# A change to a kernel

A Trainium2 kernel in Tile for eight cores. Each change is traced through the code before it is run; then its result is given, and at the end why.

## The inputs

From the reference program:

~~~python
D_MODEL = 1024
BATCH = 1
SEQ = 256
DEPTH = 1
DEC_BATCH = 1
DEC_SEQ = 1024
PAST_LEN = 128
H_RET = 4
DK_RET = 128
DV_RET = 128
RET_CHUNK = 128
H_HG = 4
DK_HG = 128
DV_HG = 128
HG_CHUNK = 64
N_EXPERTS = 16
CAPACITY_FACTOR = 2
D_EXPERT = 2048
ROPE_BASE = 10000.0
NORM_EPS = 1e-6
RET_QK = H_RET * DK_RET
RET_V = H_RET * DV_RET
HG_K = H_HG * DK_HG
HG_V = H_HG * DV_HG
COL_SIZES = [RET_QK, RET_QK, RET_V, RET_V, HG_K, HG_V, HG_K, HG_K, HG_V, D_MODEL, D_MODEL]
D_IN = int(sum(COL_SIZES))
kernel_name = "hybrid_bidir_retention_hgrn2_ec_moe"
_drawn_inputs = setup_float32
def setup_float32(seed: int = 0) -> dict:
    key = jax.random.key(0)
    ks = jax.random.split(key, 24)
    nrm = lambda k, shape, scale: jax.random.normal(k, shape, jnp.float32) * scale
    gain = lambda k, shape: 1.0 + 0.01 * jax.random.normal(k, shape, jnp.float32)
    L, D = DEPTH, D_MODEL
    return {
        "x_prompt": nrm(ks[0], (BATCH, SEQ, D), 1.0),
        "x_sample": nrm(ks[1], (DEC_BATCH, DEC_SEQ, D), 1.0),
        "c_prompt": nrm(ks[2], (BATCH, D), 1.0),
        "c_sample": nrm(ks[3], (DEC_BATCH, D), 1.0),
        "w_ada": nrm(ks[4], (L, D, 6 * D), 0.5 * D ** -0.5),
        "b_ada": nrm(ks[5], (L, 6 * D), 0.01),
        "g_pre1": gain(ks[6], (L, D)),
        "g_post1": gain(ks[7], (L, D)),
        "w_in": nrm(ks[8], (L, D, D_IN), D ** -0.5),
        "gn_ret": gain(ks[9], (L, RET_V)),
        "gn_hg": gain(ks[10], (L, HG_V)),
        "lb_logits": nrm(ks[11], (L + 1, HG_K), 0.5),
        "w_br_ret": nrm(ks[12], (L, RET_V, D), RET_V ** -0.5),
        "w_br_hg": nrm(ks[13], (L, HG_V, D), HG_V ** -0.5),
        "w_out": nrm(ks[14], (L, D, D), D ** -0.5),
        "g_pre2": gain(ks[15], (L, D)),
        "g_post2": gain(ks[16], (L, D)),
        "w_router": nrm(ks[17], (L, D, N_EXPERTS), D ** -0.5),
        "w_gate": nrm(ks[18], (L, N_EXPERTS, D, D_EXPERT), D ** -0.5),
        "w_up": nrm(ks[19], (L, N_EXPERTS, D, D_EXPERT), D ** -0.5),
        "w_down": nrm(ks[20], (L, N_EXPERTS, D_EXPERT, D), D_EXPERT ** -0.5),
    }
def setup_float32(seed=0):
    import zlib
    import numpy as np
    out = dict(_drawn_inputs(seed))
    spreads = {}
    factors = {'g_pre1': 2.843,
     'g_post1': 3.163,
     'gn_ret': 6.272,
     'gn_hg': 5.029,
     'g_pre2': 2.682,
     'g_post2': 8.0}
    for name, (base, spread) in spreads.items():
        noise = np.random.default_rng([zlib.crc32(name.encode()), seed]).standard_normal(out[name].shape)
        drawn = base * np.exp(spread * noise) if base else spread * noise
        out[name] = __import__('jax').numpy.asarray(drawn.astype(out[name].dtype))
    for name, factor in factors.items():
        out[name] = (out[name] * factor).astype(out[name].dtype)
    return out
def setup_inputs():
    return {k: jnp.asarray(v).astype(jnp.bfloat16) for k, v in setup_float32(0).items()}
~~~

## The kernel

This version passes the check below. Parts that the changes do not touch are left out, as marked.

~~~python
import numpy as np
from concourse import mybir, bass, tile
from concourse.kernels.custom_comms.mesh import tile_mesh_reducescatter_device
from concourse.kernels.custom_comms.operand import DstId, remote_transfer
from concourse.libnrt import (
    TRN2_NUM_CORES_PER_NODE,
    PhysicalAddress,
    get_dma_mask_from_physical,
    logical_to_physical_core_id,
)
F32 = mybir.dt.float32
BF = mybir.dt.bfloat16
F16 = mybir.dt.float16
I32 = mybir.dt.int32
I16 = mybir.dt.int16
A = mybir.AluOpType
AF = mybir.ActivationFunctionType
G8 = [list(range(8))]
EPS = 1e-6
NT = 1680
def input_shard_spec():
    e8 = (None, ("core_a", "core_b", "hbm"), None, None)
    return {
        "x_prompt": (None, "hbm", None),
        "x_sample": (None, "hbm", None),
        "w_gate": e8,
        "w_up": e8,
        "w_down": e8,
    }
def _tables():
    tab = np.zeros((8, 128, NT), np.float32)
    inv = 1.0 / (np.float32(10000.0) ** (np.arange(64, dtype=np.float32) / np.float32(64)))
    for pid in range(8):
# ... lines 34 to 37 left out
        T = tab[pid]
# ... lines 39 to 57 left out
    cst = np.zeros((128, 128 + 128 + 64 + 64 + 128 + 2), np.float32)
# ... lines 59 to 67 left out
    for g in range(8):
        R = 2 * (g % 4) + g // 4
# ... lines 70 to 85 left out
def kernel(tc, ins, outs):
# ... lines 87 to 95 left out
    V, S, PE, PO, SP = nc.vector, nc.scalar, nc.tensor, nc.gpsimd, nc.sync
    es = ExitStack()
    def ag(dst, src, pat):
        with tc.collective(replica_groups=G8, shared_outs=[dst], sems=1) as cc:
            inc = cc.remote_dma_broadcast_einops(dst, src, remote_sem=cc.sems[0], repeat=pat)
            cc.wait_inc(cc.sems[0], inc, acquire=[dst])
    def pair(dst, src):
        with tc.collective(replica_groups=G8, shared_outs=[dst], sems=2) as cc:
            passed = cc.remote_sem_update_broadcast(cc.sems[1]).ins
            for arm in tc.SwitchCoreId([mybir.EngineType.Pool], n=4 * TRN2_NUM_CORES_PER_NODE):
                _p2p(cc, arm, arm.logical ^ 1, [(src, dst, 8)])
            cc.wait_inc(cc.sems[0], 8, acquire=[dst])
            cc.wait_inc(cc.sems[1], passed.remote_sem_inc(), acquire=[dst])
    with es:
        per = es.enter_context(tc.tile_pool(name="per", bufs=1))
        ps = es.enter_context(tc.tile_pool(name="ps", bufs=1, space=bass.MemoryType.PSUM))
        w1s, mes, zes = ExitStack(), ExitStack(), ExitStack()
        w1 = w1s.enter_context(tc.tile_pool(name="w1", bufs=1, side="right"))
        wzp = zes.enter_context(tc.tile_pool(name="wzp", bufs=1, side="right"))
        fr = mes.enter_context(tc.tile_pool(name="fr", bufs=1))
        def pst(tag, bufs, shape=(128, 512), dt=F32):
            return ps.tile(list(shape), dt, name=tag, tag=tag, bufs=bufs)
        def psS(shape=(128, 512), dt=F32):
            return pst("s", 3, shape, dt)
        def psP(shape=(128, 512), dt=F32):
            return pst("p", 2, shape, dt)
        def mt(nme, shape=(128, 640), dt=F32, tag=None, bufs=1):
            return fr.tile(list(shape), dt, name=nme, tag=tag or nme, bufs=bufs)
# ... lines 124 to 131 left out
        cst = per.tile([128, 514], F32, name="cst")
        PO.dma_start(out=cst[:], in_=cstd[:, :])
        IDF, ONF = cst[:, 0:128], cst[:, 128:256]
# ... lines 135 to 145 left out
        slot = {"kr": 0, "vr": 1, "ih": 2, "ff": 3, "fb": 4, "qr": 5, "qh": 6, "gr": 7, "gh": 8}
        tab = mt("tab", (128, NT))
        def lw(*nms):
            for nme in nms:
                SP.dma_start(out=wh[:, :, slot[nme], :], in_=wiv[:, :, bass.ds(h * 128 + gcol[nme], 128)])
        lw("ff")
        wz = wzp.tile([128, 8, 2048], BF, name="wz")
        wbr = w1.tile([128, 2, 4, 1024], BF, name="wbr")
        wo = w1.tile([128, 8, 1024], BF, name="wo")
        wr = per.tile([128, 8, 16], BF, name="wr")
        IDB = per.tile([128, 128], BF, name="IDB")
        V.tensor_copy(out=IDB[:], in_=IDF)
        IDH = per.tile([128, 128], F16, name="IDH")
        V.tensor_copy(out=IDH[:], in_=IDF)
        ONB = per.tile([128, 128], BF, name="ONB")
        V.tensor_copy(out=ONB[:], in_=ONF)
        ONS = per.tile([128, 128], BF, name="ONS")
        V.tensor_scalar(out=ONS[:], in0=ONF, scalar1=1.0 / 1024, scalar2=None, op0=A.mult)
        eps = per.tile([128, 1], F32, name="eps")
# ... lines 165 to 167 left out
        vc = per.tile([128, 100], F32, name="vc")
        V.tensor_copy(out=vc[:], in_=pv[:])
# ... lines 170 to 172 left out
        V.tensor_scalar(out=cs[:], in0=cs[:], scalar1=0.5, scalar2=0.5, op0=A.mult, op1=A.add)
        V.tensor_tensor(out=cs[:], in0=cs[:], in1=vc[:, 0:16], op=A.mult)
        ch = mt("ch", (128, 8, 4), F16)
        csv = cs[:].rearrange("p (s k) -> p k s", s=2)
        V.tensor_copy(out=ch[:, :, 0:2], in_=csv)
        V.tensor_tensor(out=ch[:, :, 2:4], in0=csv, in1=ch[:, :, 0:2], op=A.subtract)
        lb = per.tile([128, 4], F32, name="lb")
        V.tensor_tensor(out=lb[:, 3:4], in0=vc[:, 98:99], in1=vc[:, 99:100], op=A.subtract)
        S.activation(out=lb[:, 0:1], in_=lb[:, 3:4], func=AF.Tanh, scale=0.5)
        V.tensor_scalar(out=lb[:, 1:2], in0=lb[:, 0:1], scalar1=-0.25, scalar2=0.25, op0=A.mult, op1=A.add)
        V.tensor_scalar(out=lb[:, 2:3], in0=lb[:, 0:1], scalar1=0.25, scalar2=-0.25, op0=A.mult, op1=A.add)
        V.tensor_scalar(out=lb[:, 3:4], in0=lb[:, 0:1], scalar1=0.25, scalar2=0.75, op0=A.mult, op1=A.add)
        FSC, NFSC, FBI = lb[:, 1:2], lb[:, 2:3], lb[:, 3:4]
        gq = per.tile([128, 2], F32, name="gq")
        V.tensor_scalar(out=gq[:], in0=vc[:, 96:98], scalar1=0.25, scalar2=None, op0=A.mult)
        mods = per.tile([128, 48, 2], F32, name="mods")
        def late_loads(pay):
            dep = pay[0:1, 0, 0:1]
            def ld(out, in_, corner):
                PO.tensor_copy(out=corner, in_=dep)
                SP.dma_start(out=out, in_=in_)
            def lwd(*nms):
                for nme in nms:
                    ld(wh[:, :, slot[nme], :], wiv[:, :, bass.ds(h * 128 + gcol[nme], 128)], wh[0:1, 0, slot[nme], 0:1])
            lwd("fb", "gr", "gh")
            ld(tab[:], tabd[bass.ds(pid, 1), :, :].rearrange("a p n -> (a p) n"), tab[0:1, 0:1])
            lwd("vr", "ih", "kr")
            ld(wa[:, :, 256:768], adv[:, :, bass.ds(pid * 512 + 2048, 512)], wa[0:1, 0, 256:257])
# ... lines 201 to 209 left out
        def modpart(c0, n, m0):
            pm = psP((128, n, 4))
            for j in range(n):
                for k in range(8):
# ... lines 214 to 216 left out
            V.tensor_copy(out=pml[:], in_=pm[:, :, 2:4])
            V.tensor_tensor(out=pay[:], in0=pm[:, :, 0:2], in1=pml[:], op=A.add)
            dst = mt(f"md{n}", (128, 8, n * 2))
            ag(dst[:], pay[:].rearrange("p a b -> p (a b)"), "R p f -> S p R f")
            if n == 2:
                late_loads(pay)
            def take():
                V.tensor_tensor(out=mods[:, m0:m0 + 8 * n, :], in0=dst[:].rearrange("p r (n s) -> p (r n) s", s=2),
                                in1=vc[:, 48 + m0:48 + m0 + 8 * n].unsqueeze(2).to_broadcast([128, 8 * n, 2]), op=A.add)
            return take
        modpart(0, 2, 0)()
        s1 = per.tile([128, 8, 2], F32, name="s1")
        b82 = lambda x: x.unsqueeze(2).to_broadcast([128, 8, 2])
        V.scalar_tensor_tensor(out=s1[:], in0=mods[:, 8:16, :], scalar=1.0, in1=b82(gpre1), op0=A.add, op1=A.mult)
        sh1 = mods[:, 0:8, :]
        ss = mt("ss", (128, 5))
# ... lines 233 to 239 left out
        def rstd_small(dst, src, scale, n):
            S.activation(out=dst, in_=src, func=AF.Sqrt, scale=scale, bias=eps[0:n, :])
            V.reciprocal(out=dst, in_=dst)
# ... lines 243 to 245 left out
        V.tensor_copy(out=rsh[:], in_=rs[:])
        rshf = mt("rshf", (128, 5))
        V.tensor_copy(out=rshf[:], in_=rsh[:])
        rsl = mt("rsl", (128, 5))
        V.tensor_tensor(out=rsl[:], in0=rs[:], in1=rshf[:], op=A.subtract)
        DG = mt("DG", (128, 5, 2, 128), F16, tag="PB")
# ... lines 252 to 257 left out
        for kk in range(2):
            pp = psP((128, 4, 128))
            for k4 in range(4):
                k = kk * 4 + k4
                for i in range(2):
                    PE.matmul(pp[:, k4, :], xt[:, 0, k * 128:k * 128 + 128], DG[:, 0, i, :], start=(i == 0), stop=(i == 1))
            for k4 in range(4):
                k = kk * 4 + k4
                V.tensor_scalar(out=h32[:, k, :], in0=pp[:, k4, :], scalar1=s1[:, k, 0:1], scalar2=sh1[:, k, 0:1], op0=A.mult, op1=A.add)
        V.tensor_copy(out=hT[:, :, 0:128], in_=h32[:])
        V.tensor_tensor(out=hl[:], in0=h32[:], in1=hT[:, :, 0:128], op=A.subtract)
        for k in range(8):
            pq = psS()
            for j in range(4):
                for i in range(2):
# ... lines 273 to 275 left out
            else:
                V.tensor_scalar(out=hT[:, k, 128:640], in0=pq[:], scalar1=s1[:, k, 1:2], scalar2=sh1[:, k, 1:2], op0=A.mult, op1=A.add)
        ho = w1.tile([128, 8, 160], F16, name="ho")
        hol = w1.tile([128, 8, 32], F16, name="hol")
        V.tensor_copy(out=ho[:, :, 0:32], in_=hT[:, :, bass.ds(h * 32, 32)])
        V.tensor_copy(out=ho[:, :, 32:160], in_=hT[:, :, bass.ds(h * 128 + 128, 128)])
        V.tensor_copy(out=hol[:], in_=hl[:, :, bass.ds(h * 32, 32)])
        sz = w1.tile([128, 8, 2, 128], F16, name="sz")
        szp = w1.tile([128, 8, 2, 32], F32, name="szp")
        def zproj(m):
            pz = psS((128, 2, 160))
            for br in range(2):
                c0 = br * 1024 + m * 128
                for k in range(8):
                    w = wz[:, k, c0:c0 + 128]
                    if k == 7:
                        PE.matmul(pz[:, br, 0:32], w, hol[:, k, :], start=False, stop=False)
                    PE.matmul(pz[:, br, :], w, ho[:, k, :], start=(k == 0), stop=(k == 7))
                    if k < 7:
                        PE.matmul(pz[:, br, 0:32], w, hol[:, k, :], start=False, stop=False)
            S.activation(out=sz[:, m], in_=pz[:, :, 32:160], func=AF.Tanh, scale=0.5)
            S.activation(out=szp[:, m], in_=pz[:, :, 0:32], func=AF.Tanh, scale=0.5)
        def proj(nme):
            a, b = psS(), psP((128, 128))
            i = slot[nme]
            for k in range(8):
                w = wh[:, k, i, :]
                PE.matmul(a[:], w, hT[:, k, 128:640], start=(k == 0), stop=(k == 7))
                PE.matmul(b[:], w, hT[:, k, 0:128], start=(k == 0), stop=False)
                PE.matmul(b[:], w, hl[:, k, :], start=False, stop=(k == 7))
            return a, b
        def rot(nme, tag):
            a, b = proj(nme)
            r = mt("r" + nme, tag=tag)
            sw = mt("sw" + nme, tag="sw")
            for (o, src) in ((0, b), (128, a)):
                n = src.shape[-1]
                S.activation(out=sw[0:64, o:o + n], in_=src[64:128, :], func=AF.Copy)
                S.activation(out=sw[64:128, o:o + n], in_=src[0:64, :], func=AF.Copy)
                V.tensor_tensor(out=r[:, o:o + n], in0=src[:], in1=tab[:, o:o + n], op=A.mult)
            PO.tensor_tensor(out=sw[:], in0=sw[:], in1=tab[:, 640:1280], op=A.mult)
            V.tensor_tensor(out=r[:], in0=r[:], in1=sw[:], op=A.add)
            return r
        PP = mt("PP", (128, 2, 641))
        V.memset(PP[:, :, 0:1], 0.0)
        K1, sig, SG = {}, {}, {}
        for nme, sl in (("ff", 1), ("fb", 0)):
# ... lines 323 to 326 left out
            kx = mt("k" + nme)
            PO.tensor_scalar(out=kx[:], in0=sg[:], scalar1=NFSC, scalar2=FSC, op0=A.mult, op1=A.add)
            K1[sl], sig[sl] = kx, sg
        for nme in ("gr", "gh"):
            a, b = proj(nme)
            sg = mt("sg" + nme)
            for (o, src) in ((0, b), (128, a)):
                n = src.shape[-1]
                S.activation(out=sg[:, o:o + n], in_=src[:], func=AF.Tanh, scale=0.5)
                V.scalar_tensor_tensor(out=sg[:, o:o + n], in0=sg[:, o:o + n], scalar=1.0, in1=src[:], op0=A.add, op1=A.mult)
            SG[nme] = sg
        for sl in (1, 0):
            S.activation(out=sig[sl][:], in_=sig[sl][:], func=AF.Ln, scale=FSC, bias=FBI)
            V.tensor_tensor_scan(out=PP[:, sl, 1:641], data0=ONF[:, 0:1].to_broadcast([128, 640]), data1=sig[sl][:],
                                 initial=0.0, op0=A.mult, op1=A.add)
        take2 = modpart(256, 4, 16)
        Vc = mt("Vc", (128, 5, 128))
        In = mt("In", (128, 5, 128))
        VT = mt("VT", (128, 2, 5, 256), tag="wa")
# ... lines 346 to 348 left out
        for j in range(5):
            pn = psS((128, 256))
            for k in range(8):
                w2 = wh[:, k, 1:3, :].rearrange("p a c -> p (a c)")
# ... lines 353 to 357 left out
        V.tensor_scalar(out=vm[:], in0=vm[:], scalar1=1.0 / 128, scalar2=None, op0=A.mult)
        V.tensor_tensor(out=Vc[:], in0=Vc[:], in1=vm[:].unsqueeze(2).to_broadcast([128, 5, 128]), op=A.subtract)
        V.tensor_scalar(out=Vf[:, :, 0:128], in0=Vc[:], scalar1=tab[:, 1672:1673], scalar2=None, op0=A.mult)
        V.tensor_scalar(out=Vf[:, :, 128:256], in0=Vc[:], scalar1=tab[:, 1673:1674], scalar2=None, op0=A.mult)
        kr = rot("kr", "kr")
        e1 = mt("e1", (128, 2, 10))
        e2 = mt("e2", (128, 2, 10))
        gg = mt("gg", (128, 2, 9))
        KH, QE = {}, {}
        for sl in (1, 0):
# ... lines 368 to 370 left out
            V.tensor_tensor(out=d[:].rearrange("p (c i) -> p c i", i=64),
                            in0=Pz[:, sl:sl + 640].rearrange("p (c i) -> p c i", i=64),
                            in1=mid.unsqueeze(2).to_broadcast([128, 10, 64]), op=A.subtract)
            dk = mt(f"dk{sl}")
            sgn = 1.0 if sl == 1 else -1.0
# ... lines 376 to 386 left out
        V.tensor_tensor(out=e1[:], in0=mid2, in1=PP[:, :, 0:640:64], op=A.subtract)
        V.tensor_tensor(out=e2[:], in0=PP[:, :, 64:641:64], in1=mid2, op=A.subtract)
        V.tensor_tensor(out=gg[:], in0=PP[:, :, 96:640:64], in1=PP[:, :, 32:576:64], op=A.subtract)
# ... lines 390 to 399 left out
        E = mt("E", (128, 2, 4, 128))
        KN = mt("KN", (128, 5, 128))
        for j in range(5):
            pk = psP((128, 128))
            PE.transpose(pk[:], kr[:, j * 128:j * 128 + 128], IDF)
            S.activation(out=KN[:, j, :], in_=pk[:], func=AF.Copy)
        Rf = mt("Rf", (128, 5, 128))
        Rb = mt("Rb", (128, 5, 128))
        for j in range(5):
            pk = psP((128, 256))
            PE.matmul(pk[:], KN[:, j, :], Vf[:, j, :], start=True, stop=True)
            S.activation(out=TB[:, j, :], in_=pk[:], func=AF.Copy)
        gC = tab[:, 1674:1675]
        V.tensor_copy(out=E[:, :, 0, :], in_=TB[:, 0, :].rearrange("p (a b) -> p a b", a=2))
        V.tensor_copy(out=Rf[:, 2, :], in_=TB[:, 1, 0:128])
        for j in (2, 3, 4):
            o = Rf[:, j + 1, :] if j < 4 else E[:, 0, 1, :]
            V.scalar_tensor_tensor(out=o, in0=Rf[:, j, :], scalar=gC, in1=TB[:, j, 0:128], op0=A.mult, op1=A.add)
        V.tensor_copy(out=Rb[:, 3, :], in_=TB[:, 4, 128:256])
        for j in (3, 2, 1):
            o = Rb[:, j - 1, :] if j > 1 else E[:, 1, 1, :]
            V.scalar_tensor_tensor(out=o, in0=Rb[:, j, :], scalar=gC, in1=TB[:, j, 128:256], op0=A.mult, op1=A.add)
        SS = mt("SS", (128, 2, 10, 128), tag="xt")
        kn = {}
        for sl in (1, 0):
            kn[sl] = mt(f"kn{sl}", (128, 5, 128))
            for j in range(5):
                pk = psP((128, 128))
                PE.transpose(pk[:], KH[sl][:, j * 128:j * 128 + 128], IDF)
                if j % 2:
                    V.tensor_copy(out=kn[sl][:, j, :], in_=pk[:])
                else:
                    S.activation(out=kn[sl][:, j, :], in_=pk[:], func=AF.Copy)
        TP = [psP((128, 2, 128)) for _ in range(2)]
        TS = {1: [pst("ys", 2, (128, 4, 128)) for _ in range(2)], 0: [psS((128, 4, 128)) for _ in range(2)]}
        tmat = lambda sl, c: TP[c][:, sl, :] if c < 2 else TS[sl][c % 2][:, c // 2 - 1, :]
        for c in range(10):
            r = slice(64 * (c % 2), 64 * (c % 2) + 64)
            for sl in (1, 0):
                c_ = c if sl == 1 else (1 - c if c < 2 else 11 - c)
                r = slice(64 * (c_ % 2), 64 * (c_ % 2) + 64)
                PE.matmul(tmat(sl, c_), kn[sl][r, c_ // 2, :], In[r, c_ // 2, :], start=True, stop=True)
        PH2 = mt("PH2", (128, 5, 64), tag="sigff")
        zz = mt("zz", (128, 32))
        V.memset(zz[:], 0.0)
        pf = pst("yp", 1, (128, 5, 64))
        pb = psP((128, 5, 64))
        def hscores(sl, po):
            for c in range(10):
                b0, n, c0 = 64 * (c % 2), c // 2, c * 64
                kh, qe = KH[sl], QE[sl]
                lo, hi = slice(c0, c0 + 32), slice(c0 + 32, c0 + 64)
                if sl == 1:
                    PE.matmul(po[b0:b0 + 64, n, 32:64], kh[:, c0:c0 + 64], qe[:, hi], start=True, stop=True)
                    PE.matmul(po[b0:b0 + 32, n, 0:32], kh[:, lo], qe[:, lo], start=True, stop=True)
                    PE.matmul(po[b0 + 32:b0 + 64, n, 0:32], kh[:, hi], zz[:], start=True, stop=True)
                else:
                    PE.matmul(po[b0:b0 + 64, n, 0:32], kh[:, c0:c0 + 64], qe[:, lo], start=True, stop=True)
                    PE.matmul(po[b0 + 32:b0 + 64, n, 32:64], kh[:, hi], qe[:, hi], start=True, stop=True)
                    PE.matmul(po[b0:b0 + 32, n, 32:64], kh[:, lo], zz[:], start=True, stop=True)
        hscores(1, pf)
        zproj(0)
        hscores(0, pb)
        zproj(1)
        zproj(2)
        st8 = {}
        for seg, cc_ in (("p", [0, 1]), ("s", list(range(2, 10)))):
            for n in range(len(cc_)):
                for sl in (1, 0):
                    c = cc_[n] if sl == 1 else cc_[-1 - n]
                    pk = tmat(sl, c)
                    U = mt(f"U{sl}", (128, 128), tag=f"U{sl}", bufs=2)
                    if n == 0:
                        V.tensor_copy(out=U[:], in_=pk)
                    else:
                        pc, pU = st8[sl]
                        gi = min(c, pc)
                        V.scalar_tensor_tensor(out=U[:], in0=pU[:], scalar=gg[:, sl, gi:gi + 1], in1=pk, op0=A.mult, op1=A.add)
                        S.activation(out=SS[:, sl, c, :], in_=pU[:], func=AF.Copy, scale=gg[:, sl, gi:gi + 1])
                    st8[sl] = (c, U)
                    if n == len(cc_) - 1:
                        ee = (e2 if sl == 1 else e1)[:, sl, c:c + 1]
                        V.tensor_scalar(out=E[:, 1 - sl, 2 + (seg == "s"), :], in0=U[:], scalar1=ee, scalar2=None, op0=A.mult)
        snd = mt("snd", (128, 512), tag="kn0")
        V.tensor_copy(out=snd[:], in_=E[:, bass.ds(t, 1), :, :].rearrange("p a b c -> p (a b c)"))
        Sin = mt("Sin", (128, 4, 128))
        pair(Sin[:].rearrange("p a b -> p (a b)"), snd[:])
        PB = mt("PB", (128, 5, 128))
        V.memset(PB[:], 0.0)
        mb = lambda o: cst[:, o:o + 64].unsqueeze(1).to_broadcast([128, 5, 64])
        V.tensor_tensor(out=PH2[:], in0=pb[:], in1=mb(320), op=A.mult)
        for b0 in (0, 64):
            bs = slice(b0, b0 + 64)
            V.tensor_tensor(out=PB[bs, :, bs], in0=pf[bs], in1=mb(256)[bs], op=A.mult)
            V.tensor_tensor(out=PB[bs, :, bs], in0=PB[bs, :, bs], in1=PH2[bs], op=A.add)
        PT = mt("PT", (128, 5, 128), tag="sw")
        pp = psS()
        pp0 = psP((128, 128))
        for j in range(5):
            o = pp0[:] if j == 0 else pp[:, (j - 1) * 128:j * 128]
            PE.matmul(o, kr[:, j * 128:j * 128 + 128], qr[:, j * 128:j * 128 + 128], start=True, stop=True)
        V.tensor_tensor(out=PT[:, 0, :], in0=pp0[:], in1=tab[:, 1280:1408], op=A.mult)
        V.tensor_tensor(out=PT[:, 1:5, :], in0=pp[:].rearrange("p (a b) -> p a b", a=4),
                        in1=tab[:, 1280:1408].unsqueeze(1).to_broadcast([128, 4, 128]), op=A.mult)
        zproj(3)
        zproj(4)
        QBF = mt("QBF", (128, 2, 640), tag="wa")
        QC = mt("QC", tag="KN")
        t5 = lambda o: tab[:, o:o + 128].unsqueeze(1).to_broadcast([128, 5, 128])
        v5 = lambda x: x.rearrange("p (a b) -> p a b", a=5)
        V.tensor_tensor(out=v5(QBF[:, 1, :]), in0=v5(qr[:]), in1=t5(1408), op=A.mult)
        V.tensor_tensor(out=v5(QBF[:, 0, :]), in0=v5(qr[:]), in1=t5(1536), op=A.mult)
        V.tensor_tensor(out=v5(QC[:]), in0=v5(QBF[:, bass.ds(t, 1), :].rearrange("p a b -> p (a b)")),
                        in1=tab[:, 1664:1669].unsqueeze(2).to_broadcast([128, 5, 128]), op=A.mult)
        QCH = mt("QCH", tag="kn1")
        PPf = PP[:].rearrange("p a b -> p (a b)")
        rf = mt("rf", (128, 2))
        V.tensor_copy(out=rf[:, 0:1], in_=PPf[:, bass.ds(t * 513 + 128, 1)])
        V.tensor_copy(out=rf[:, 1:2], in_=PPf[:, bass.ds(t * 129 + 640, 1)])
        V.tensor_scalar(out=rf[:], in0=rf[:], scalar1=tab[:, 1676:1677], scalar2=None, op0=A.mult)
        V.tensor_copy(out=QCH[:], in_=PPf[:, bass.ds(t * 642, 640)])
        S.activation(out=QCH[:, 0:128], in_=QCH[:, 0:128], func=AF.Exp, scale=tab[:, 1675:1676], bias=rf[:, 0:1])
        S.activation(out=QCH[:, 128:640], in_=QCH[:, 128:640], func=AF.Exp, scale=tab[:, 1675:1676], bias=rf[:, 1:2])
        V.tensor_tensor(out=QCH[:], in0=QCH[:], in1=qh[:], op=A.mult)
        xo = mt("xo", (128, 2, 1024), BF, tag="wh")
        SP.dma_start(out=xo[:, 0, :], in_=ins["x_sample"][0, bass.ds(h * 128, 128), :])
        SP.dma_start(out=xo[0:32, 1, :], in_=ins["x_prompt"][0, bass.ds(h * 32, 32), :])
        x1 = per.tile([128, 8, 160], F32, name="x1")
        pxs = psP((128, 8, 128), BF)
        pxp = psP((128, 8, 32), BF)
        for k in range(8):
            PE.transpose(pxs[:, k, :], xo[:, 0, k * 128:k * 128 + 128], IDB[:])
            PE.transpose(pxp[:, k, :], xo[0:32, 1, k * 128:k * 128 + 128], IDB[0:32, 0:32])
        S.activation(out=x1[:, :, 32:160], in_=pxs[:], func=AF.Copy)
        S.activation(out=x1[:, :, 0:32], in_=pxp[:], func=AF.Copy)
        take2()
        gp1 = per.tile([128, 8, 2], F32, name="gp1")
        V.tensor_tensor(out=gp1[:], in0=mods[:, 16:24, :], in1=b82(gpost1), op=A.mult)
        s2 = per.tile([128, 8, 2], F32, name="s2")
        V.scalar_tensor_tensor(out=s2[:], in0=mods[:, 32:40, :], scalar=1.0, in1=b82(gpre2), op0=A.add, op1=A.mult)
        gv = per.tile([128, 3, 8, 2], F16, name="gv")
        V.tensor_tensor(out=gv[:, 0], in0=mods[:, 40:48, :], in1=b82(gpost2), op=A.mult)
        V.tensor_copy(out=gv[:, 1], in_=mods[:, 24:32, :])
        V.tensor_tensor(out=gv[:, 2], in0=mods[:, 24:32, :], in1=gv[:, 1], op=A.subtract)
        wrs = per.tile([128, 2, 8, 16], F32, name="wrs")
        shw = per.tile([128, 2, 16], F32, name="shw")
        for s_ in range(2):
            V.scalar_tensor_tensor(out=wrs[:, 1 - s_], in0=wr[:], scalar=-1.0, in1=s2[:, :, s_:s_ + 1].to_broadcast([128, 8, 16]), op0=A.mult, op1=A.mult)
            px = psP((128, 16))
            for k in range(8):
                for i in (1, 2):
                    PE.matmul(px[:], gv[:, i, k, s_:s_ + 1].to_broadcast([128, 128]), wr[:, k, :], start=(k == 0 and i == 1), stop=(k == 7 and i == 2))
            V.tensor_scalar(out=shw[:, 1 - s_, :], in0=px[:], scalar1=-1.0, scalar2=None, op0=A.mult)
        yrs = pst("ys", 2)
        yhs = pst("ys", 2)
        yp = pst("yp", 1, (128, 256))
        yro = lambda j: yp[:, 0:128] if j == 0 else yrs[:, (j - 1) * 128:j * 128]
        yho = lambda j: yp[:, 128:256] if j == 0 else yhs[:, (j - 1) * 128:j * 128]
        for j in range(5):
            o, qs = yro(j), slice(j * 128, j * 128 + 128)
            PE.matmul(o, Vc[:, j, :], PT[:, j, :], start=True, stop=False)
            if j >= 2:
                PE.matmul(o, Rf[:, j, :], QBF[:, 1, qs], start=False, stop=False)
            if 1 <= j <= 3:
                PE.matmul(o, Rb[:, j, :], QBF[:, 0, qs], start=False, stop=False)
            PE.matmul(o, Sin[:, 0 if j == 0 else 1, :], QC[:, qs], start=False, stop=True)
        for n in range(5):
            o = yho(n)
            PE.matmul(o, In[:, n, :], PB[:, n, :], start=True, stop=False)
            for c in (2 * n, 2 * n + 1):
                qs = slice(c * 64, c * 64 + 64)
                oc = o[:, (c % 2) * 64:(c % 2) * 64 + 64]
                if c not in (0, 2):
                    PE.matmul(oc, SS[:, 1, c, :], QE[1][:, qs], start=False, stop=False)
                if c not in (1, 9):
                    PE.matmul(oc, SS[:, 0, c, :], QE[0][:, qs], start=False, stop=False)
            PE.matmul(o, Sin[:, 2 if n == 0 else 3, :], QCH[:, n * 128:n * 128 + 128], start=False, stop=True)
        yb = mt("yb", (128, 8, 384), F16, tag="wh")
        PO.memset(yb[:], 0.0)
        ybv = yb[:].rearrange("p (h t) f -> p t h f", t=2)[:, bass.ds(t, 1), :, :].rearrange("p a h f -> p (a h) f")
        RT = mt("RT", (128, 10))
        for m, (ys, po, nme) in enumerate(((yrs, 0, "gr"), (yhs, 128, "gh"))):
            sq = mt(f"sq{m}", (128, 640), BF, tag=("sigff", "sigfb")[m])
            S.activation(out=sq[:, 0:128], in_=yp[:, po:po + 128], func=AF.Square)
            S.activation(out=sq[:, 128:640], in_=ys[:], func=AF.Square)
            pr = psP((128, 5))
            for j in range(5):
                PE.matmul(pr[:, j:j + 1], sq[:, j * 128:j * 128 + 128], ONB[:, 0:1], start=True, stop=True)
            S.activation(out=RT[:, 5 * m:5 * m + 5], in_=pr[:], func=AF.Sqrt, scale=1.0 / 128, bias=eps[:])
            V.reciprocal(out=RT[:, 5 * m:5 * m + 5], in_=RT[:, 5 * m:5 * m + 5])
            sg = SG[nme]
            V.scalar_tensor_tensor(out=sg[:, 0:128], in0=sg[:, 0:128], scalar=gq[:, m:m + 1], in1=yp[:, po:po + 128], op0=A.mult, op1=A.mult)
            V.scalar_tensor_tensor(out=sg[:, 128:640], in0=sg[:, 128:640], scalar=gq[:, m:m + 1], in1=ys[:], op0=A.mult, op1=A.mult)
        for m, nme in enumerate(("gr", "gh")):
            pr = psS()
            pr0 = psP((128, 128))
            for j in range(5):
                o = pr0[:] if j == 0 else pr[:, (j - 1) * 128:j * 128]
                PE.matmul(o, RT[:, 5 * m + j:5 * m + j + 1].to_broadcast([128, 128]), IDF, start=True, stop=True)
            sg = SG[nme]
            h4 = lambda x: x.rearrange("p (h f) -> p h f", h=4)
            V.tensor_tensor(out=sg[:, 0:128], in0=sg[:, 0:128], in1=pr0[:], op=A.mult)
            yhi = mt(f"yhi{m}", (128, 128), F16, tag=f"U{m}", bufs=2)
            V.tensor_copy(out=yhi[:], in_=sg[:, 0:128])
            V.tensor_copy(out=ybv[:, :, m * 160:m * 160 + 32], in_=h4(yhi[:]))
            V.tensor_tensor(out=ybv[:, :, 320 + m * 32:352 + m * 32], in0=h4(sg[:, 0:128]), in1=h4(yhi[:]), op=A.subtract)
            V.tensor_tensor(out=ybv[:, :, m * 160 + 32:m * 160 + 160], in0=h4(sg[:, 128:640]), in1=h4(pr[:]), op=A.mult)
        yr = mt("yr", (128, 8, 384), F16, tag="xt")
        with tc.collective(replica_groups=G8, shared_outs=[yr[:]], sems=1) as cc:
            inc = cc.remote_dma_broadcast_einops(yr[:], yb[:], remote_sem=cc.sems[0], rearrange="R p S f -> S p R f")
            cc.wait_inc(cc.sems[0], inc, acquire=[yr[:]])
        for m in range(5, 8):
            zproj(m)
        zes.close()
        yop = w1s.enter_context(tc.tile_pool(name="yop", bufs=1, side="right"))
        yo = yop.tile([128, 4, 384], F16, name="yo")
        V.tensor_copy(out=yo[:], in_=yr[:].rearrange("p (h t) f -> p t h f", t=2)[:, bass.ds(t, 1), :, :].rearrange("p a h f -> p (a h) f"))
        mes.close()
        ma = es.enter_context(tc.tile_pool(name="ma", bufs=1))
        x1n = ma.tile([128, 2, 1024], F32, name="x1n")
        gp2n = ma.tile([128, 2, 1024], F16, name="gp2n")
        chunks = {}
        def load_chunk(pool, tag, e, kind, q, dep=None):
            tl = pool.tile([128, 4096], BF, name=f"{kind}{e}{q}", tag=tag, bufs=1)
            if dep is not None:
                PO.tensor_copy(out=tl[0:1, 0:1], in_=dep)
            if kind == "d":
                v = tl[:].rearrange("p (k c) -> p k c", k=4)
                src = ins["w_down"][0, e].rearrange("(k p) c -> p k c", p=128)[:, q * 4:q * 4 + 4, :]
            else:
                v = tl[:].rearrange("p (k c) -> p k c", k=8)
                src = ins["w_gate" if kind == "g" else "w_up"][0, e].rearrange("(k p) c -> p k c", p=128)[:, :, q * 512:q * 512 + 512]
            SP.dma_start(out=v, in_=src)
            chunks[(e, kind, q)] = v
        rp = es.enter_context(tc.tile_pool(name="rp", bufs=1))
        rid = rp.tile([128, 1280], F16, name="rid")
        S.dma_start(out=rid[:], in_=ridd[:, :].to_broadcast([128, 1280]))
        bes = ExitStack()
        bp = bes.enter_context(tc.tile_pool(name="bp", bufs=1))
# ... lines 639 to 641 left out
        mg = bp.tile([128, 8, 160], F16, name="mg")
        mgl = bp.tile([128, 8, 32], F16, name="mgl")
        mp = bp.tile([128, 8, 32], F32, name="mp")
        for m in range(8):
            pbk = psS((128, 2, 160))
            for br in range(2):
                for k in range(4):
# ... lines 649 to 654 left out
            gm = bp.tile([128, 2, 160], F32, name="gm", tag="gm", bufs=2)
            V.scalar_tensor_tensor(out=gm[:, :, 32:160], in0=sz[:, m], scalar=1.0, in1=pbk[:, :, 32:160], op0=A.add, op1=A.mult)
            V.scalar_tensor_tensor(out=gm[:, :, 0:32], in0=szp[:, m], scalar=1.0, in1=pbk[:, :, 0:32], op0=A.add, op1=A.mult)
            V.tensor_tensor(out=mg[:, m, :], in0=gm[:, 0, :], in1=gm[:, 1, :], op=A.add)
            PO.tensor_tensor(out=mp[:, m, :], in0=gm[:, 0, 0:32], in1=gm[:, 1, 0:32], op=A.add)
            PO.tensor_tensor(out=mgl[:, m, :], in0=mp[:, m, :], in1=mg[:, m, 0:32], op=A.subtract)
        def rows(i, dst, ss_=(0, 1)):
            for s_ in ss_:
                for k2 in range(2):
                    px = psS()
                    for k4 in range(4):
                        PE.matmul(px[:, k4 * 128:k4 * 128 + 128], gv[:, i, k2 * 4 + k4, s_:s_ + 1].to_broadcast([128, 128]), IDH[:], start=True, stop=True)
                    S.activation(out=dst[:, 1 - s_, k2 * 512:k2 * 512 + 512], in_=px[:], func=AF.Copy)
        zs = bp.tile([128, 8, 160], F32, name="zs")
        sq = bp.tile([128, 8, 160], BF, name="sq")
        pms = psP((128, 2))
        SEG = ((0, slice(0, 32)), (1, slice(32, 160)))
        for m in range(8):
            pz = psS((128, 160))
            for k in range(8):
                w = wo[:, k, m * 128:m * 128 + 128]
# ... lines 676 to 683 left out
        LH = (slice(32, 160), slice(0, 128))
# ... lines 685 to 687 left out
        sh2n = bp.tile([128, 2, 1024], F16, name="sh2n")
        w1s.close()
        r2p = es.enter_context(tc.tile_pool(name="r2p", bufs=1, side="right"))
        r1 = bp.tile([128, 2], F32, name="r1")
        S.activation(out=r1[:], in_=pms[:], func=AF.Sqrt, bias=eps[:])
        V.reciprocal(out=r1[:], in_=r1[:])
        rows(1, sh2n, (0,))
        pr1 = psP((128, 160))
        PE.matmul(pr1[:, 32:160], r1[:, 0:1].to_broadcast([128, 128]), IDF, start=True, stop=True)
        PE.matmul(pr1[:, 0:32], r1[0:32, 1:2].to_broadcast([32, 128]), cst[0:32, 0:32], start=True, stop=True)
        rows(1, sh2n, (1,))
        x1h = bp.tile([128, 8, 160], F16, name="x1h")
        pss = pst("ys", 2, (128, 2, 17))
        psl = pst("ys", 2, (128, 2, 16))
        for k4 in range(4):
            kk = slice(2 * k4, 2 * k4 + 2)
            V.tensor_tensor(out=zs[:, kk, :], in0=zs[:, kk, :], in1=pr1[:].unsqueeze(1).to_broadcast([128, 2, 160]), op=A.mult)
            V.tensor_tensor(out=x1[:, kk, :], in0=x1[:, kk, :], in1=zs[:, kk, :], op=A.add)
            S.activation(out=sq[:, kk, :], in_=x1[:, kk, :], func=AF.Square)
            for s_, c_ in SEG:
                n = c_.stop - c_.start
                PO.tensor_tensor(out=x1h[:, kk, c_], in0=x1[:, kk, c_], in1=s2[:, kk, s_:s_ + 1].to_broadcast([128, 2, n]), op=A.mult)
            for k in range(2 * k4, 2 * k4 + 2):
                for i in range(2):
                    PE.matmul((pss, psl)[i][:, i, 0:16], x1[:, k, LH[i]], wrs[:, i, k, :], start=(k == 0), stop=(k == 7))
        af = per.tile([128, 2, 16], F32, name="af")
        h2n = bp.tile([128, 2, 1056], I16, name="h2n")
        sm = bp.tile([128, 4, 2], F32, name="sm")
        lg = bp.tile([128, 2, 16], F32, name="lg")
        psq = psP((128, 2))
        for i in range(2):
            for k in range(8):
                PE.matmul(psq[:, i:i + 1], sq[:, k, LH[i]], ONS[:, 0:1], start=(k == 0), stop=(k == 7))
        r2, mnl, sme = (sm[:, q, :] for q in range(3))
        b16 = lambda x: x.unsqueeze(2).to_broadcast([128, 2, 16])
        S.activation(out=r2, in_=psq[:], func=AF.Sqrt, bias=eps[:])
        S.activation(out=sm[:, 3, 0:1], in_=eps[:], func=AF.Exp)
        V.reciprocal(out=r2, in_=r2)
        for i, p in enumerate((pss, psl)):
            V.scalar_tensor_tensor(out=lg[:, i, :], in0=p[:, i, 0:16], scalar=sm[:, 0, i:i + 1], in1=shw[:, i, :], op0=A.mult, op1=A.add)
        V.tensor_reduce(out=mnl, in_=lg[:], axis=mybir.AxisListType.X, op=A.min)
        V.tensor_tensor(out=lg[:], in0=lg[:], in1=b16(mnl), op=A.subtract)
        S.activation(out=lg[:], in_=lg[:], func=AF.Exp, scale=-1.0)
        S.activation(out=sm[:, 3, 0:1], in_=eps[:], func=AF.Silu)
        V.tensor_reduce(out=sme, in_=lg[:], axis=mybir.AxisListType.X, op=A.add)
        V.reciprocal(out=sme, in_=sme)
        V.tensor_tensor(out=af[:], in0=lg[:], in1=b16(sme), op=A.mult)
        afa = per.tile([128, 8, 32], F32, name="afa")
        ag(afa[:], af[:].rearrange("p a b -> p (a b)"), "R p f -> S p R f")
        hall = nc.dram_tensor("hall", [1024, 1056], I16)
        halp = nc.dram_tensor("halp", [256, 1056], I16)
        pn = [psS((128, 1024), F16) for _ in range(2)]
        def h2rows(i):
            s_, c_ = SEG[1 - i]
            n = c_.stop - c_.start
            V.scalar_tensor_tensor(out=h2n[0:n, i, 0:1024].bitcast(BF), in0=pn[i][0:n, :], scalar=sm[0:n, 0, i:i + 1], in1=sh2n[0:n, i, :], op0=A.mult, op1=A.add)
            V.tensor_copy(out=h2n[0:n, i, 1024:1056].bitcast(F32), in_=af[0:n, i, :])
        for i in range(2):
# ... lines 746 to 750 left out
        ams = rp.tile([128, 8, 2], F32, name="ams")
        amp = rp.tile([128, 2, 2], F32, name="amp")
        afv = afa[:].rearrange("p (h t) c -> p t h c", t=2)
        V.tensor_copy(out=ams[:].rearrange("p (t h) c -> p t h c", t=2), in_=afv[:, :, :, bass.ds(pid * 2, 2)])
# ... lines 755 to 761 left out
        for q in range(2):
            load_chunk(r2p, f"r{q}", 0, "d", q, ams[0:1, 0, 0:1].bitcast(BF)[:, 0:1])
        IOT, IOT32 = cst[:, 512:513], cst[:, 513:514]
        junk = rp.tile([128, 1024], BF, name="junk")
        cnt = rp.tile([128, 8], F32, name="cnt")
        cnh = rp.tile([128, 8], F16, name="cnh")
        TID = rp.tile([128, 128], F32, name="TID")
        V.tensor_scalar(out=TID[:], in0=cst[:, 384:512], scalar1=1e-37, scalar2=None, op0=A.mult)
        PTs = [rp.tile([128, 1024], BF, name=f"PTs{j}") for j in range(2)]
        PTp = rp.tile([64, 256], BF, name="PTp")
        idx = rp.tile([128, 2, 3], F32, name="idx")
        idi = rp.tile([128, 2, 2], I32, name="idi")
        gat = rp.tile([128, 2, 2], F32, name="gat")
        xe = []
        def rank(j):
            row = rp.tile([128, 1280], F32, name="row", tag="row", bufs=1)
            pr = psS((128, 256))
            for g in range(2):
                PE.matmul(pr[:, g * 128:g * 128 + 128], amp[:, g, j:j + 1].to_broadcast([128, 128]), IDF, start=True, stop=True)
            S.activation(out=row[:, 1024:1280], in_=pr[:], func=AF.Copy)
            for half in range(2):
                pr = psS()
                for g4 in range(4):
                    PE.matmul(pr[:, g4 * 128:g4 * 128 + 128], ams[:, half * 4 + g4, j:j + 1].to_broadcast([128, 128]), IDF, start=True, stop=True)
                S.activation(out=row[:, half * 512:half * 512 + 512], in_=pr[:], func=AF.Copy)
            yield "rows"
            rk0, rk1 = pst("ys", 2), pst("ys", 2)
            rkp = psP((128, 256))
            def ranks(nt, a, o, c0_, blk):
                def close(g, cmp):
                    w = (nt - g) * 128
                    if g < nt - 1:
                        S.activation(out=junk[:, 128:w], in_=cmp[:, 128:w], func=AF.Identity, scale=-1.0, bias=ONF[:, 0:1], accum_out=cnt[:, c0_ + g:c0_ + g + 1])
                    for b0 in range(g // 4 * 4, nt, 4):
                        b, e = max(b0, g), min(b0 + 4, nt)
                        PE.matmul(blk(b, e), ONB[:], cmp[:, (b - g) * 128:(e - g) * 128], start=(g == 0), stop=False)
                prev = None
                for g in range(nt):
# ... lines 800 to 802 left out
                    prev = cmp = rp.tile([128, 1024], BF, name="cmp", tag="cmp", bufs=3)
# ... lines 804 to 812 left out
                for g in range(nt - 1):
                    PE.matmul(blk(g, g + 1), cnh[:, c0_ + g:c0_ + g + 1].to_broadcast([128, 128]), IDH[:], start=False, stop=(g % 4 == 3 or g == nt - 2))
            pj = slice(32 * j, 32 * j + 32)
            jkk = rp.tile([128, 512], F32, name="jkk", tag="jkk", bufs=1)
            xg = rp.tile([128, 1056], I16, name=f"xg{j}", tag="xg", bufs=1)
            xgp = rp.tile([32, 1056], I16, name=f"xgp{j}", tag="xgp", bufs=1)
            pg = ranks(2, amp, 1024, 0, lambda b, e: rkp[:, b * 128:e * 128])
            sg = ranks(8, ams, 0, 1, lambda b, e: (rk0, rk1)[b // 4][:, b % 4 * 128:b % 4 * 128 + (e - b) * 128])
            for it in (pg, pg, sg, pg, sg, pg, sg):
                next(it)
# ... lines 823 to 831 left out
            for q, rk in ((0, rk0), (1, rk1)):
                V.scalar_tensor_tensor(out=jkk[:], in0=rk[:], scalar=IOT, in1=rid[:, q * 512:q * 512 + 512], op0=A.is_equal, op1=A.mult, accum_out=idx[:, j, q:q + 1])
                yield
            V.tensor_tensor(out=idi[:, j, 0:1], in0=idx[:, j, 0:1], in1=idx[:, j, 1:2], op=A.add)
            PO.indirect_dma_start(xg[:], None, hall[:, :], bass.IndirectOffsetOnAxis(ap=idi[:, j, 0:1], axis=0))
            for q, rk in ((0, rk0), (1, rk1)):
# ... lines 838 to 841 left out
            if j == 1:
                yield
                yield
            px = psS((128, 8, 128), BF)
            pq = psP((128, 8, 32), BF)
            for k in range(8):
                PE.transpose(pq[:, k, :], xgp[:, k * 128:k * 128 + 128].bitcast(BF), IDB[0:32, 0:32])
            for k in range(8):
                PE.transpose(px[:, k, :], xg[:, k * 128:k * 128 + 128].bitcast(BF), IDB[:])
            xe_ = rp.tile([128, 8, 160], BF, name=f"xe{j}")
# ... lines 852 to 878 left out
        mo = es.enter_context(tc.tile_pool(name="mo", bufs=1))
# ... lines 880 to 888 left out
        yes = [mo.tile([128, 1024], BF, name=f"yes{j}") for j in range(2)]
        yep = mo.tile([64, 1024], BF, name="yep")
        act = mo.tile([128, 16, 160], BF, name="act")
        yT = mo.tile([128, 8, 160], BF, name="yT")
        CH = ((0, 512), (512, 256), (768, 256))
        xch = []
        fin = {}
        def combine(dh):
# ... lines 897 to 909 left out
            for q in range(ns):
                pc = pst("ys", 2, (128, nb, dn))
                for b in range(nb):
                    R = q * nb + b
# ... lines 914 to 926 left out
        r3 = mo.tile([128, 2, 4], F32, name="rms3")
        rr = mo.tile([128, 2], F32, name="rr")
        jf = mo.tile([128, 2, 1024], F32, name="jf")
        jq = mo.tile([128, 512], BF, name="jq")
        def finish(a, i, n):
            ds_ = slice(a * 512, a * 512 + 512)
            V.scalar_tensor_tensor(out=fo[a][0:n, i, :], in0=jf[0:n, i, ds_], scalar=rr[0:n, i:i + 1], in1=x1n[0:n, i, ds_], op0=A.mult, op1=A.add)
# ... lines 934 to 948 left out
        def down(j, m):
            pd = psS((128, 160))
            for f in range(16):
                PE.matmul(pd[:], chunks[(j, "d", f // 4)][:, f % 4, m * 128:m * 128 + 128], act[:, f, :], start=(f == 0), stop=(f == 15))
            S.activation(out=yT[:, m, :], in_=pd[:], func=AF.Copy)
        def natural(j, dh):
            d0, dn = CH[dh]
            nm, ds_ = dn // 128, slice(d0, d0 + dn)
            pj = slice(32 * j, 32 * j + 32)
            pt = psS((128, dn), BF)
            pt2 = psS((64, dn), BF)
            for m in range(nm):
                PE.transpose(pt2[pj, m * 128:m * 128 + 128], yT[:, d0 // 128 + m, 128:160], IDB[:])
            for m in range(nm):
                PE.transpose(pt[:, m * 128:m * 128 + 128], yT[:, d0 // 128 + m, 0:128], IDB[:])
            V.tensor_scalar(out=yep[pj, ds_], in0=pt2[pj, :], scalar1=gat[pj, j, 1:2], scalar2=None, op0=A.mult)
            V.tensor_scalar(out=yes[j][:, ds_], in0=pt[:], scalar1=gat[:, j, 0:1], scalar2=None, op0=A.mult)
        V.memset(r3[:], 0.0)
        for j in range(2):
# ... lines 968 to 970 left out
            for f in range(16):
# ... lines 972 to 976 left out
                sl_ = mo.tile([128, 160], F32, name="sl", tag="sl", bufs=2)
# ... lines 978 to 989 left out
        fs = [ma.tile([128, 8, 512], BF, name=f"fs{a}", tag=f"c{a}", bufs=1) for a in range(2)]
        fp = [ma.tile([32, 8, 512], BF, name=f"fp{a}", tag=f"c{2 + a}", bufs=1) for a in range(2)]
        for x in fs + fp:
            PO.memset(x[:], 0.0)
        xt = [(r2p if i < 6 else mo).tile([(128, 32)[i % 2], 8 if i < 4 else 16, 512 if i < 4 else 256], BF, name=f"xt{i}", tag=f"r{i}", bufs=1) for i in range(8)]
# ... lines 995 to 1011 left out
        fo = [ma.tile([128, 2, 512], BF, name=f"fo{a}", tag=f"c{4 + a}", bufs=1) for a in range(2)]
        V.tensor_tensor(out=r3[:, :, 3], in0=r3[:, :, 0], in1=r3[:, :, 1], op=A.add)
        V.tensor_scalar(out=r3[:, :, 3], in0=r3[:, :, 3], scalar1=1.0 / 1024, scalar2=EPS, op0=A.mult, op1=A.add)
# ... lines 1015 to 1031 left out
~~~

## The check

Each version is built for the chip and then run in the instruction-level simulator with its race detector on. The run must end, and the outputs must be finite and agree with the reference within bounds. A version can fail by a data race, a semaphore race, a deadlock, NaN or inf, wrong values, a read of memory that it has not written, or a refusal by the build. The simulator fills memory that was never written with NaN and refuses most reads of bytes that still belong to an earlier tile. Tile gives a tile its slot at its first write; tiles of one tag take their slots in the order in which the code first writes them, while other ready work may be reordered; a deadlock over slots is found when the kernel is built.

## Change 1, to the kernel above

~~~diff
--- before.py
+++ after.py
@@ -440,11 +440,10 @@
                 r = slice(64 * (c_ % 2), 64 * (c_ % 2) + 64)
                 PE.matmul(tmat(sl, c_), kn[sl][r, c_ // 2, :], In[r, c_ // 2, :], start=True, stop=True)
         PH2 = mt("PH2", (128, 5, 64), tag="sigff")
-        zz = mt("zz", (128, 32))
-        V.memset(zz[:], 0.0)
         pf = pst("yp", 1, (128, 5, 64))
         pb = psP((128, 5, 64))
         def hscores(sl, po):
+            V.memset(po[:], 0.0)
             for c in range(10):
                 b0, n, c0 = 64 * (c % 2), c // 2, c * 64
                 kh, qe = KH[sl], QE[sl]
@@ -452,16 +451,11 @@
                 if sl == 1:
                     PE.matmul(po[b0:b0 + 64, n, 32:64], kh[:, c0:c0 + 64], qe[:, hi], start=True, stop=True)
                     PE.matmul(po[b0:b0 + 32, n, 0:32], kh[:, lo], qe[:, lo], start=True, stop=True)
-                    PE.matmul(po[b0 + 32:b0 + 64, n, 0:32], kh[:, hi], zz[:], start=True, stop=True)
                 else:
                     PE.matmul(po[b0:b0 + 64, n, 0:32], kh[:, c0:c0 + 64], qe[:, lo], start=True, stop=True)
                     PE.matmul(po[b0 + 32:b0 + 64, n, 32:64], kh[:, hi], qe[:, hi], start=True, stop=True)
-                    PE.matmul(po[b0:b0 + 32, n, 32:64], kh[:, lo], zz[:], start=True, stop=True)
         hscores(1, pf)
-        zproj(0)
         hscores(0, pb)
-        zproj(1)
-        zproj(2)
         st8 = {}
         for seg, cc_ in (("p", [0, 1]), ("s", list(range(2, 10)))):
             for n in range(len(cc_)):
@@ -484,25 +478,14 @@
         V.tensor_copy(out=snd[:], in_=E[:, bass.ds(t, 1), :, :].rearrange("p a b c -> p (a b c)"))
         Sin = mt("Sin", (128, 4, 128))
         pair(Sin[:].rearrange("p a b -> p (a b)"), snd[:])
-        PB = mt("PB", (128, 5, 128))
-        V.memset(PB[:], 0.0)
-        mb = lambda o: cst[:, o:o + 64].unsqueeze(1).to_broadcast([128, 5, 64])
-        V.tensor_tensor(out=PH2[:], in0=pb[:], in1=mb(320), op=A.mult)
-        for b0 in (0, 64):
-            bs = slice(b0, b0 + 64)
-            V.tensor_tensor(out=PB[bs, :, bs], in0=pf[bs], in1=mb(256)[bs], op=A.mult)
-            V.tensor_tensor(out=PB[bs, :, bs], in0=PB[bs, :, bs], in1=PH2[bs], op=A.add)
-        PT = mt("PT", (128, 5, 128), tag="sw")
         pp = psS()
         pp0 = psP((128, 128))
         for j in range(5):
             o = pp0[:] if j == 0 else pp[:, (j - 1) * 128:j * 128]
             PE.matmul(o, kr[:, j * 128:j * 128 + 128], qr[:, j * 128:j * 128 + 128], start=True, stop=True)
-        V.tensor_tensor(out=PT[:, 0, :], in0=pp0[:], in1=tab[:, 1280:1408], op=A.mult)
-        V.tensor_tensor(out=PT[:, 1:5, :], in0=pp[:].rearrange("p (a b) -> p a b", a=4),
-                        in1=tab[:, 1280:1408].unsqueeze(1).to_broadcast([128, 4, 128]), op=A.mult)
-        zproj(3)
-        zproj(4)
+        zproj(0)
+        zproj(1)
+        zproj(2)
         QBF = mt("QBF", (128, 2, 640), tag="wa")
         QC = mt("QC", tag="KN")
         t5 = lambda o: tab[:, o:o + 128].unsqueeze(1).to_broadcast([128, 5, 128])
@@ -521,6 +504,18 @@
         S.activation(out=QCH[:, 0:128], in_=QCH[:, 0:128], func=AF.Exp, scale=tab[:, 1675:1676], bias=rf[:, 0:1])
         S.activation(out=QCH[:, 128:640], in_=QCH[:, 128:640], func=AF.Exp, scale=tab[:, 1675:1676], bias=rf[:, 1:2])
         V.tensor_tensor(out=QCH[:], in0=QCH[:], in1=qh[:], op=A.mult)
+        PT = mt("PT", (128, 5, 128), tag="sw")
+        V.tensor_tensor(out=PT[:, 0, :], in0=pp0[:], in1=tab[:, 1280:1408], op=A.mult)
+        V.tensor_tensor(out=PT[:, 1:5, :], in0=pp[:].rearrange("p (a b) -> p a b", a=4),
+                        in1=tab[:, 1280:1408].unsqueeze(1).to_broadcast([128, 4, 128]), op=A.mult)
+        PB = mt("PB", (128, 5, 128))
+        V.memset(PB[:], 0.0)
+        mb = lambda o: cst[:, o:o + 64].unsqueeze(1).to_broadcast([128, 5, 64])
+        V.tensor_tensor(out=PH2[:], in0=pb[:], in1=mb(320), op=A.mult)
+        for b0 in (0, 64):
+            bs = slice(b0, b0 + 64)
+            V.tensor_tensor(out=PB[bs, :, bs], in0=pf[bs], in1=mb(256)[bs], op=A.mult)
+            V.tensor_tensor(out=PB[bs, :, bs], in0=PB[bs, :, bs], in1=PH2[bs], op=A.add)
         xo = mt("xo", (128, 2, 1024), BF, tag="wh")
         SP.dma_start(out=xo[:, 0, :], in_=ins["x_sample"][0, bass.ds(h * 128, 128), :])
         SP.dma_start(out=xo[0:32, 1, :], in_=ins["x_prompt"][0, bass.ds(h * 32, 32), :])
@@ -608,7 +603,7 @@
         with tc.collective(replica_groups=G8, shared_outs=[yr[:]], sems=1) as cc:
             inc = cc.remote_dma_broadcast_einops(yr[:], yb[:], remote_sem=cc.sems[0], rearrange="R p S f -> S p R f")
             cc.wait_inc(cc.sems[0], inc, acquire=[yr[:]])
-        for m in range(5, 8):
+        for m in range(3, 8):
             zproj(m)
         zes.close()
         yop = w1s.enter_context(tc.tile_pool(name="yop", bufs=1, side="right"))
~~~

### Trace

1. The hunks, in order.
 - (a) `zz` and its memset go. `hscores` now begins with `V.memset(po[:], 0.0)` (`pf`: tag "yp"; `pb`: tag "p").
 - (b) The two `zz[:]` matmuls go, and `zproj(0..2)` leave this place (tag "s").
 - (c) The PB and PT blocks are cut. `pp` ("s") and `pp0` ("p") now precede `zproj(0..2)`, and `zproj(3)`, `zproj(4)` are cut.
 - (d) PT (tag "sw"), then PB with PH2, are inserted after the QCH multiply.
 - (e) The loop after the collective becomes `range(3, 8)`.

2. Does every read element of `pf` and `pb` have a writer? For sl=1, c=0: b0=0, n=0; the matmuls write partitions 0:64 columns 32:64 and partitions 0:32 columns 0:32. Partitions 32:64, columns 0:32 keep the memset. For c=5: b0=64, n=2; partitions 96:128, columns 0:32 are left. For c=9: b0=64, n=4; the same corner. For sl=0 the remaining corner is `b0:b0+32`, columns 32:64. The memset covers all of (128,5,64), so every corner holds 0.0, the value the `zz` product gave.

3. Does a later `start=True` destroy those zeros? Each matmul clears has_written bits over its bank and quadrants. The Trainium skill's PSUM page says only bits are cleared, and bytes not written keep their data and stay readable by VectorE. Every product here is a single start-and-stop matmul, so nothing accumulates on cleared bits; outputs start at quadrant boundaries and span 32 or 64 partitions, leaving no inactive partitions in a written quadrant. The zeros survive.

4. Is the memset legal and ordered? The destination is F32 in PSUM, a 4-byte write from VectorE, which is allowed. It and the matmuls go through the same tile `po`, with overlapping bytes, so Tile puts a semaphore between V and PE. The later V reads of `pf[bs]` and `pb[:]` are likewise ordered after PE. Two live tiles do not share a bank, so no collision arises.

5. Can the memset of `pb` block its own engine? Tag "p" has 2 slots, filled by `TP[0]`, `TP[1]`. The memset, first write of `pb`, needs `TP[0]` or `TP[1]` freed. The readers of `TP[0]` are V instructions written later: segment "p" n=0, sl=1, c=0 copies it; n=1, sl=0, c=0 reads it through `scalar_tensor_tensor`. An in-order V queue in code order would hang. The slot is assigned at the first write, though, and other ready work may move ahead.

6. Are those readers ready without `pb`? `U` has `bufs=2` per sl, so n=0 and n=1 fit in two slots. Inputs are `TP`, written by PE before `hscores`, and `gg`, already computed. The `E` write uses `e1`, `e2`. None reads `pb`, `pf` or anything from `zproj`. Nor is any of them a first write in tag "p". They can run before the memset, free `TP[0]`, and release it; no dependency cycle exists.

7. Does `pp0` close a cycle? It takes the tag's other slot; the readers of `TP[1]` are sl=0 n=0 and sl=1 n=1 in the same set. `pb` and `pp0` are then held until PB and PT, after QCH. `pxs` is the next "p" tile, written after both blocks. Nothing in QBF, QC or QCH asks for tag "p".

8. Tag "s": `TS[0]` takes two slots, `pp` the third. `zproj(0)`, the middle `zproj(1)` and the last `zproj(2)` need slots freed by the scan's reads of `TS[0]`; those need only V, S and SBUF. `pp` stays until PT, leaving two slots for the three projections, each drained by two `S.activation` calls. No cycle.

9. Tag "yp" has one slot: `pf` is held until PB, and `yp` is first written by the `yro(0)` matmul, after PB, which it needs no earlier. The "ys" tiles are unaffected.

10. Moved SBUF tiles: PT on "sw" has no printed other user between its old and new place. PH2 on "sigff" is still before `sq0`. PB and PT are written before their first PE reads. QCH on "kn1" and QC on "KN" do not depend on the moved blocks. Space shrinks by `zz`.

11. Do all eight projections run? 0..2, then 3..7; each `sz[:, m]`, `szp[:, m]` is written once, before the gm loop. `wz` is read before `zes.close()`; `ho`, `hol`, `sz` live in `w1`, closed later. The yr collective shares no bytes with them.

12. Weighing: the riskiest access is `V.memset(po[:], 0.0)` on `pb`, waiting for V readers written below it. The copy `V.tensor_copy(out=U[:], in_=pk)` and its n=1 successor are ready independently, and that closes it under the reordering rule. The values match the old zero products. A pass is forecast, with the remaining doubt on that slot wait.

Verdict before the run: it passes the check (chance of passing: 83 in 100).

### Result

The version deadlocked.

~~~text
concourse.bass_interp.DeadlockException: Deadlock detected!
Tile p_863 (needed by I-885, InstMemset from kernel.py::446) is waiting for a slot of tag 'p' (without tag= or offset=, a tile's tag is its name) of pool 'ps' (bufs=2); all of that tag's slots are held by p_835, p_836.
If the tiles on a line above must be live at the same time, raise bufs= for their tag or give some of them another tag.
Core 0, ins I-886, InstMatmult from kernel.py::455 deadlocked waiting for instruction I-885, InstMemset from kernel.py::446 to complete in instruction I-886
Core 0, ins I-887, InstMatmult from kernel.py::456 deadlocked waiting for instruction I-885, InstMemset from kernel.py::446 to complete in instruction I-887
Core 0, ins I-887, InstMatmult from kernel.py::456 deadlocked waiting for instruction I-886, InstMatmult from kernel.py::455 to start in instruction I-887
Core 0, ins I-888, InstMatmult from kernel.py::455 deadlocked waiting for instruction I-885, InstMemset from kernel.py::446 to complete in instruction I-888
Core 0, ins I-888, InstMatmult from kernel.py::455 deadlocked waiting for instruction I-887, InstMatmult from kernel.py::456 to start in instruction I-888
Core 0, ins I-888, InstMatmult from kernel.py::455 deadlocked waiting for instruction I-886, InstMatmult from kernel.py::455 to start in instruction I-888
Core 0, ins I-889, InstMatmult from kernel.py::456 deadlocked waiting for instruction I-885, InstMemset from kernel.py::446 to complete in instruction I-889
Core 0, ins I-889, InstMatmult from kernel.py::456 deadlocked waiting for instruction I-886, InstMatmult from kernel.py::455 to start in instruction I-889
Core 0, ins I-889, InstMatmult from kernel.py::456 deadlocked waiting for instruction I-887, InstMatmult from kernels/ti
~~~

## Trying a fix

The message, cut at its end, says that memset I-885 needs p_863 (`pb`) while p_835 and p_836 (`TP[0]`, `TP[1]`) hold both slots of tag "p". I-886 to I-889 are the matmuls behind it. Step 5 saw the hang; step 6 wrongly let later V work pass. The new `V.memset(po[:], 0.0)` moved `pb`'s first write from PE to V. All readers of `TP` are V instructions written below it: two copies at n=0 and two `scalar_tensor_tensor` at n=1 of segment "p". They stay behind the waiting memset. A repair must put that memset after these readers. Moving the second `hscores` call below the scan keeps the change's zero fill. `pf` has its own slot of tag "yp", so its call may stay.

~~~diff
--- before.py
+++ after.py
@@ -456,5 +456,4 @@
                     PE.matmul(po[b0 + 32:b0 + 64, n, 32:64], kh[:, hi], qe[:, hi], start=True, stop=True)
         hscores(1, pf)
-        hscores(0, pb)
         st8 = {}
         for seg, cc_ in (("p", [0, 1]), ("s", list(range(2, 10)))):
@@ -475,4 +474,5 @@
                         ee = (e2 if sl == 1 else e1)[:, sl, c:c + 1]
                         V.tensor_scalar(out=E[:, 1 - sl, 2 + (seg == "s"), :], in0=U[:], scalar1=ee, scalar2=None, op0=A.mult)
+        hscores(0, pb)
         snd = mt("snd", (128, 512), tag="kn0")
         V.tensor_copy(out=snd[:], in_=E[:, bass.ds(t, 1), :, :].rearrange("p a b c -> p (a b c)"))
~~~

All four V reads of `TP` now precede the memset of `pb`, and the scan needs nothing from `pb`. `pb` still comes before `pp0` in tag "p", and `pp0` takes the other freed slot. Tag "s" then serves `pp` and three projections after the scan has read `TS[0]`. The remaining risk is another V or PE wait exposed by the late PT and PB blocks; their inputs are all issued earlier, so a pass is likely. Chance of passing: 86 in 100.

The patched version passed the check.

The run confirms that the build no longer stops once the second `hscores` call stands below the scan; the patched version was not run on a chip. The patch cures the fault, but it writes the memset and matmuls of `pb` below segment "s" too, which the slot wait does not require. "A repair must put that memset after these readers" is too strong: a first write on another engine would also leave V free.

## Why change 1 failed

Under `tc.manual_schedule()`, a slot wait on an engine must not stand before the same engine's releasing reads. The message names the waiting memset and the tiles that hold the slots; that the releasing reads are on V and stand below it comes from the printed code, and the patch that passed bears it out. In the passing kernel the first write of `pb` was a `PE.matmul`, so PE waited for the slot while V went on to the scan and freed it.

On a chip. The build stops while the instructions are being ordered, so no program exists and nothing reaches a chip.

The trace in hindsight. Step 6 went wrong by closing the wait with "They can run before the memset, free `TP[0]`, and release it; no dependency cycle exists." It assumed that readers written later are bound to overtake because they have no data dependency on `pb`. Here `tc.manual_schedule()` makes every engine issue in the written order, so ready work on V is not reordered past the memset.

Comparing the engine of each first write before and after would have shown the difference, with every releasing read on V. Step 12 repeats the false closure as "that closes it under the reordering rule". Step 8's "No cycle" leans on it too: the scan's reads of `TS[0]` are also V instructions written below the waiting memset. Step 6's fact that no reader is a first write in tag "p" holds but does not settle the order on V. Steps 2 and 3, on the zeroed corners, do not bear on the stop; the patched version keeps the zero fill and passed.

To carry over. When a change moves a PSUM tile's first write to another engine, check whether all slots of its tag are still held and whether the reads that free them are written later on that same engine. Inside `tc.manual_schedule()`, do not close such a wait on the hope that those reads will be scheduled ahead.
